# A change to a kernel

A Trainium2 kernel in Tile. Each change is traced through the code before it is run; then its result is given, and at the end why.

## The inputs

From the reference program:

~~~python
D_MODEL = 1024
BATCH = 1
SEQ = 256
DEPTH = 2
HEAD_DIM = 64
ROPE_THETA = 10000.0
EPS = 1e-6
NEG = -1e30
TINY = 1e-30
FORCE_SCORE = 1e9
DIL_PAIRS = ((128, 1), (512, 4), (2048, 16))
N_DIL = 3
A_HEADS_PER_GROUP = 8
A_HEADS = N_DIL * A_HEADS_PER_GROUP
A_BLOCK = 128
A_OUT = A_HEADS_PER_GROUP * HEAD_DIM
B_Q_HEADS = 8
B_KV_HEADS = 2
B_GQA = B_Q_HEADS // B_KV_HEADS
CMP_LEN = 32
CMP_STRIDE = 16
CMP_HIDDEN = 256
SEL_LEN = 64
N_SELECT = 16
WIN = 512
B_BLOCK = 128
B_OUT = B_Q_HEADS * HEAD_DIM
D_FF = 2816
CONV_W = 3
A_QKV = 3 * A_HEADS * HEAD_DIM
B_QD = B_Q_HEADS * HEAD_DIM
B_KV = 3 * 2 * B_KV_HEADS * HEAD_DIM
B_GATE = 3 * B_Q_HEADS
MERGE = 2 * D_MODEL
N_IN = A_QKV + B_QD + B_KV + B_GATE + MERGE
IN_SPLITS = (A_QKV, A_QKV + B_QD, A_QKV + B_QD + B_KV, A_QKV + B_QD + B_KV + B_GATE)
kernel_name = 'hybrid_dilated_nsa_convffn'
_drawn_inputs = setup_inputs
def setup_inputs(seed: int = 0) -> dict:
    key = jax.random.key(seed)
    ks = jax.random.split(key, 18)
    def nrm(k, shape, fan):
        return jax.random.normal(k, shape, jnp.float32) * fan ** -0.5
    def gain(k, shape):
        return 1.0 + 0.01 * jax.random.normal(k, shape, jnp.float32)
    return {
        'x': jax.random.normal(ks[0], (BATCH, SEQ, D_MODEL), jnp.float32),
        'norm_mix_g': gain(ks[1], (DEPTH, D_MODEL)),
        'w_in': nrm(ks[2], (DEPTH, D_MODEL, N_IN), D_MODEL),
        'a_q_g': gain(ks[3], (DEPTH, HEAD_DIM)),
        'a_k_g': gain(ks[4], (DEPTH, HEAD_DIM)),
        'b_q_g': gain(ks[5], (DEPTH, HEAD_DIM)),
        'b_k_g': gain(ks[6], (DEPTH, 3, HEAD_DIM)),
        'cmp_pos': 0.02 * jax.random.normal(ks[7], (DEPTH, 2, CMP_LEN, HEAD_DIM), jnp.float32),
        'cmp_w1': nrm(ks[8], (DEPTH, 2, CMP_LEN * HEAD_DIM, CMP_HIDDEN), CMP_LEN * HEAD_DIM),
        'cmp_w2': nrm(ks[9], (DEPTH, 2, CMP_HIDDEN, HEAD_DIM), CMP_HIDDEN),
        'w_proj_a': nrm(ks[10], (DEPTH, A_OUT, D_MODEL), A_OUT),
        'w_proj_b': nrm(ks[11], (DEPTH, B_OUT, D_MODEL), B_OUT),
        'w_out': nrm(ks[12], (DEPTH, D_MODEL, D_MODEL), D_MODEL),
        'norm_ffn_g': gain(ks[13], (DEPTH, D_MODEL)),
        'w_up': nrm(ks[14], (DEPTH, D_MODEL, 2 * D_FF), D_MODEL),
        'conv_w': nrm(ks[15], (DEPTH, CONV_W, D_FF), CONV_W),
        'conv_b': 0.01 * jax.random.normal(ks[16], (DEPTH, D_FF), jnp.float32),
        'w_down': nrm(ks[17], (DEPTH, D_FF, D_MODEL), D_FF),
    }
def setup_inputs(seed=0):
    import zlib
    import numpy as np
    out = dict(_drawn_inputs(seed))
    spreads = {}
    factors = {'norm_mix_g': 8.0,
     'a_q_g': 8.0,
     'a_k_g': 8.0,
     'b_q_g': 8.0,
     'b_k_g': 8.0,
     'cmp_pos': 8.0,
     'norm_ffn_g': 5.255,
     'conv_b': 7.788}
    for name, (base, spread) in spreads.items():
        noise = np.random.default_rng([zlib.crc32(name.encode()), seed]).standard_normal(out[name].shape)
        drawn = base * np.exp(spread * noise) if base else spread * noise
        out[name] = __import__('jax').numpy.asarray(drawn.astype(out[name].dtype))
    for name, factor in factors.items():
        out[name] = (out[name] * factor).astype(out[name].dtype)
    return out
~~~

## The kernel

This version passes the check below. Parts that the changes do not touch are left out, as marked.

~~~python
from collections import deque
from contextlib import ExitStack
import numpy as np
import concourse.bass as bass
import concourse.tile as tile
from concourse import mybir
from concourse._compat import with_exitstack
from concourse.masks import make_identity
F32 = mybir.dt.float32
F32R = mybir.dt.float32r
BF16 = mybir.dt.bfloat16
AF = mybir.ActivationFunctionType
ALU = mybir.AluOpType
AX = mybir.AxisListType
PSUM = bass.MemoryType.PSUM
P = 128
D = 1024
S = 256
DEPTH = 2
DFF = 2816
NFT = DFF // P
EPS = 1e-6
NEG = -1e30
TINY = 1e-30
C_GELU = 0.7978845608028654
UW = 2048
A_SEGS = [(kind, hp, g) for hp in range(4) for kind in "qkv" for g in range(3)]
MERGE_AT = (1, 2, 3, 5)
W1_AT = (5, 6, 8, 10)
ORDER = np.concatenate(
    [np.arange(32) * 4 + r for r in (0, 1, 2, 3)] + [P + np.arange(32) * 4 + r for r in (3, 2, 1, 0)])
HALF = (np.concatenate([ORDER[0:64], ORDER[192:256]]), np.concatenate([ORDER[128:192], ORDER[64:128]]))
# ... lines 33 to 52 left out
N_UNITS = len(layer_units())
FFN_AT = [u[0] for u in layer_units()].index("up")
def _unit_width(u):
    if u[0] == "in" and u[1] == "c11":
        return 4 * 280
    return UW
# ... lines 59 to 69 left out
        def tiles(w):
            k, n = w.shape
            return w.reshape(k // P, P, n).transpose(1, 0, 2).reshape(P, -1)
# ... lines 73 to 92 left out
def shape_tables():
    half = 32
    inv = (np.float32(10000.0) ** (-np.arange(half, dtype=np.float32) / np.float32(half))).astype(np.float32)
    def cs(pos):
        ang = pos.astype(np.float32)[:, None] * inv[None, :]
        c, s = np.cos(ang).astype(np.float32), np.sin(ang).astype(np.float32)
        return np.concatenate([c, c], 1), np.concatenate([-s, s], 1)
# ... lines 100 to 102 left out
    ropec = np.stack([np.tile(cc, (8, 1)), np.tile(sc, (8, 1))], 1)
    def mask(q, k, d=0):
        dist = q[:, None] - k[None, :]
        ok = dist >= 0
        if d:
            ok &= (dist % d == 0) & (dist // d <= P)
        return np.where(ok, 0.0, NEG).astype(np.float32)
    t0, t1 = ORDER[:P], ORDER[P:]
# ... lines 111 to 119 left out
def by_residue(ap, t):
    r = ap.rearrange("p a (i r) -> p a r i", r=4)
    if t == 0:
        return r
    a = [list(z) for z in r.ap]
    off = r.offset + 3 * a[2][0]
    a[2][0] = -a[2][0]
    return bass.AP(tensor=r.tensor, offset=off, ap=a)
def swap_halves(ap):
    r = ap.rearrange("p h (u d) -> p h u d", u=2)
    a = [list(z) for z in r.ap]
    off = r.offset + a[2][0]
    a[2][0] = -a[2][0]
    return bass.AP(tensor=r.tensor, offset=off, ap=a)
@with_exitstack
def block_kernel(ctx, tc, xo_in, ws, g_norm, g_rope, pos, w2, conv, rope_c, ropec_c, mask_c, misc_c, out):
    nc = tc.nc
    V, A, G, T = nc.vector, nc.scalar, nc.gpsimd, nc.tensor
    com = ctx.enter_context(tc.tile_pool(name="com", bufs=1))
    acc_p = ctx.enter_context(tc.tile_pool(name="acc", bufs=3, space=PSUM))
    att_p = ctx.enter_context(tc.tile_pool(name="att", bufs=5, space=PSUM))
    def acc():
        t = acc_p.tile([P, 512], F32, name="acc")
        return t
    def att():
        t = att_p.tile([P, 512], F32, name="att")
        return t
    x = com.tile([P, 9, S], F32, name="x")
    warm = com.tile([P, 32], F32, name="warm")
    G.memset(warm, 0.0)
    gain = com.tile([P, 2 * DEPTH, 8], F32, name="gain")
    ones = com.tile([P, P], F32, name="ones")
    G.memset(ones, 1.0)
    ident = com.tile([P, P], F32, name="ident")
# ... lines 154 to 157 left out
    perm = com.tile([P, 2, P], F32, name="perm")
    masks = com.tile([P, 1152], F32, name="masks")
    misc = com.tile([P, 96], F32, name="misc")
    ropec = com.tile([P, 2, 64], F32, name="ropec")
    cossin = com.tile([P, 2, 2, 64], F32, name="cossin")
# ... lines 163 to 175 left out
    def after(i, j):
        tc.add_manual_dep(i.ins if hasattr(i, "ins") else i, (j.ins if hasattr(j, "ins") else j).name,
                          mybir.DependencyInfo(mybir.DependencyClass.NoSync, mybir.DependencyReason.DATA), reason="order")
    def load_half(i, c0, w):
        raw = com.tile([P, UW // 2], F32, name="raw", bufs=5)
        nc.sync.dma_start(raw[:, :w], ws[i][:, c0:c0 + w])
        return raw[:, :w]
    def ffn_turn(i):
        ffn_n = i % N_UNITS - FFN_AT
        return ffn_n % 3 == 0
    def prepare(upto):
        while nxt[0] < len(units) and nxt[0] <= upto:
# ... lines 188 to 198 left out
            if u[:3] == ("in", "c11", 1):
                hi, lo = [attn_pool[0].tile([P, UW], F32R, name=n, tag=tag, bufs=1) for n, tag in
                          (("hi1", "bigA"), ("lo1", "bigT"))]
            else:
                hi = pool.tile([P, UW], F32R, name="hi", bufs=nb)
                lo = pool.tile([P, UW], F32R, name="lo", bufs=nb)
            step = w // 4 if (i, w // 4) in early else w // 2
            for c0 in range(0, w, step):
# ... lines 207 to 211 left out
                def halve(i=i, h=hi[:, c], l=lo[:, c], r=raw):
                    copies[i] = A.copy(h, r)
                    if i in gate and (i == 3 or i in seen):
                        after(copies[i], gate[i])
                    seen.add(i)
                    diff = V.tensor_sub(l, r, h.bitcast(F32))
                    if i == 3:
                        after(diff, gate["fin"])
                pend.append((i, halve))
            split[i] = (hi, lo)
            nxt[0] += 1
    pend = deque()
    def flush(upto):
        while pend and pend[0][0] <= upto:
            pend.popleft()[1]()
    def next_unit(ahead=2):
        i = ui[0]
        ui[0] += 1
        flush(i)
        prepare(i + ahead - 1)
        flush(i)
        if ahead != 2 or units[i][1] in ("up", "down", "out") :
            flush(i + ahead - 1)
        return split.pop(i)
    side = deque()
    active = []
    chains = []
    def advance(gens, g):
        try:
            next(g)
        except StopIteration:
            gens.remove(g)
    def start(g):
        chains.append(g)
        advance(chains, g)
    def tick(depth=5):
        if pend:
            pend.popleft()[1]()
        for g in list(chains):
            advance(chains, g)
        for g in list(active):
            advance(active, g)
        if side and len(active) < depth:
            active.append(side.popleft())
            advance(active, active[-1])
    def drain():
        while side or active or chains:
            tick()
    def mm3(o, a_hi, a_lo, b_hi, b_lo, first, last):
        T.matmul(o, a_hi, b_hi, start=first, stop=False)
        T.matmul(o, a_lo, b_hi, start=False, stop=False)
        T.matmul(o, a_hi, b_lo, start=False, stop=last)
    def split_evac(hi, lo, src):
        A.copy(hi, src)
        V.tensor_sub(lo, src, hi.bitcast(F32))
    sums = {}
    def new_u(pool=com, name="hT"):
        u = pool.tile([P, 2, 8, S], F32R, name=name)
        sums.clear()
        return u
    def feed(u, m, gi, permute, src=None):
# ... lines 273 to 287 left out
        if m == 0:
            sums["acc"] = com.tile([P, S], F32, name="acc2", bufs=1)
        sq = sums["acc"] if m == 0 else com.tile([P, S], F32, name="sq", bufs=2)
# ... lines 291 to 296 left out
        fin = com.tile([P, S], F32, name="fin", bufs=1)
# ... lines 298 to 305 left out
    def first_squares(src):
        for m in range(0, 8, 2):
            sq = com.tile([P, 2, S], F32, name="sq2", bufs=4)
            gate[3] = A.activation(sq, src[:, m:m + 2], AF.Square)
            after(gate[3], copies[1])
            if m:
                V.tensor_add(sq, sq, sums["acc"])
            sums["acc"] = sq
        sums["fin"] = com.tile([P, S], F32, name="fin", bufs=1)
        gate["fin"] = V.tensor_add(sums["fin"], sq[:, 0], sq[:, 1])
    def rstd_col(late=False):
        ps = att()
        for t in range(2):
            T.matmul(ps[:, t:t + 1], sums["fin"][:, t * P:(t + 1) * P], ones[:, 0:1], start=True, stop=True)
        r = com.tile([P, 4, 2], F32, name="rstd", bufs=2)
        V.tensor_scalar(r[:, 0], ps[:, 0:2], 1.0 / D, EPS, op0=ALU.mult, op1=ALU.add)
        V.tensor_scalar(r[:, 1], ps[:, 0:2], 4.0 / D, 4.0 * EPS, op0=ALU.mult, op1=ALU.add)
        G.tensor_tensor(r[:, 2:4], r[:, 0:2], mhalf[:, 0:4].rearrange("p (a t) -> p a t", a=2), op=ALU.pow)
        if not late:
            diagonal(r)
        return r
    def diagonal(r):
        sums["dg"] = com.tile([P, S], F32, name="dg", bufs=1)
        for t in range(2):
            A.activation(sums["dg"][:, t * P:(t + 1) * P], ident, AF.Copy, scale=r[:, 2, t:t + 1])
    def rstd_row(r=None):
        if r is not None:
            diagonal(r)
        ps = att()
        T.matmul(ps[:, 0:S], ones, sums["dg"], start=True, stop=True)
        rb = com.tile([P, S], F32, name="rb", bufs=1)
        A.copy(rb, ps[:, 0:S])
        return rb
    def run(mms, hooks={}):
        for i, f in enumerate(mms):
            if i in hooks:
                hooks[i]()
            f()
    def feat_major(o, hi, lo, src, ms, nk):
        todo = []
        for k in range(nk):
            todo += [(o, hi[:, k, ms], src[:, 0, k], k == 0, False), (o, hi[:, k, ms], src[:, 1, k], False, False),
                     (o, lo[:, k, ms], src[:, 0, k], False, k == nk - 1)]
        return [lambda a=a: T.matmul(a[0], a[1], a[2], start=a[3], stop=a[4]) for a in todo]
    def attention_layer(l, pool, hT):
        def rsqrt8(o, ss, n, up):
            V.tensor_scalar(ss, ss, up / 64.0, up * EPS, op0=ALU.mult, op1=ALU.add)
            gate["pow"] = G.tensor_tensor(o, ss, mhalf[:, :n], op=ALU.pow)
        qS = pool.tile([P, 2, 4, S], F32R, name="qS")
        tabs = pool.tile([P, 2, 2, 5, 64], F32, name="tabs")
        gr = pool.tile([P, 2, 6, 64], F32, name="gr", tag="pt", bufs=4)
        post = pool.tile([P, 2, 16], F32, name="post")
        w2t = pool.tile([P, 2, 2, 64], F32, name="w2t")
        def rope_loads(queue):
            if l == 0:
                load = queue.dma_start(cossin, rope_c.rearrange("p (a t d) -> p a t d", a=2, t=2))
                after(load, copies[1])
            load = queue.dma_start(gr, bass.AP(tensor=g_rope.tensor, offset=g_rope.offset + l * 768, ap=[[0, P], [1, 768]])
                                   .rearrange("p (a k d) -> p a k d", a=2, k=6))
            if l == 0:
                after(load, copies[1])
        def other_loads():
            nc.sync.dma_start(post, pos[l].rearrange("p (a j) -> p a j", a=2))
            nc.sync.dma_start(w2t, w2[l].rearrange("p (a b d) -> p a b d", a=2, b=2))
            if l == 0:
                nc.sync.dma_start(ropec, ropec_c.rearrange("p (a d) -> p a d", a=2))
                nc.sync.dma_start(misc[:, 0:72], misc_c)
        def table(k0, k1):
            for a in range(2):
                i = G.tensor_tensor(tabs[:, a, :, k0:k1], cossin[:, a, :, None, :].to_broadcast([P, 2, k1 - k0, 64]),
                                    gr[:, a, None, k0:k1, :].to_broadcast([P, 2, k1 - k0, 64]), op=ALU.mult)
                if l == 0 and k0 < 3:
                    after(i, gate["pow"])
        if l:
            rope_loads(nc.sync)
            other_loads()
            table(3, 5)
        tabc = pool.tile([P, 2, 64], F32, name="tabc")
        qscA = pool.tile([P, 2, 4, 3, 2], F32, name="qscA")
        qscH = pool.tile([P, 2, 4, 2, 2], F32, name="qscH")
        qscB = pool.tile([P, 2, 8], F32, name="qscB")
        bigF = pool.tile([P, 2, 16, 2, 16], F32, name="F", tag="bigF", bufs=1)
        def big(n, tag):
            t = pool.tile([P, 2, 4, S], F32R, name=n, tag=tag, bufs=1)
            return t
        gs = pool.tile([P, 2, 3, 8], F32, name="gs")
        kS = pool.tile([P, 2, 4, S], F32R, name="kS")
        vB = pool.tile([P, 2, 2, P], F32, name="vB")
        kraw = pool.tile([P, 2, 2, P], F32, name="kraw", tag="qraw", bufs=4)
        craw = pool.tile([P, 2, 4, 64], F32, name="craw", tag="pt", bufs=4)
        oT = {}
        qkT, vA = {}, {}
        nrm = {}
        def scaled(dst, src, t, r=slice(0, P)):
            return A.activation(dst, src, AF.Copy, scale=nrm["col"][r, 2, t:t + 1])
        ready = {"b": 0, "o": 0, "t": 0, 0: 0, 1: 0, 2: 0, 3: 0}
        def rope_run(raw, kind, t, nh, ksc, fin, pre=None):
            t1 = pool.tile([P, 8, 64], F32, name="t1", bufs=4)[:, :nh]
            A.activation(t1, raw, AF.Square)
            yield
            ss = pool.tile([P, 2, 8], F32, name="rss", bufs=4)
            V.tensor_reduce(ss[:, 0, :nh], t1, axis=AX.X, op=ALU.add)
            rk = ss[:, 1, :nh] if ksc is None else ksc
            rsqrt8(rk, ss[:, 0, :nh], nh, 1.0 if ksc is None else 64.0)
            yield
            for _ in range(3 if ksc is None else 0):
                yield
            if ksc is None:
                V.tensor_tensor(raw, raw, rk[:, :, None].to_broadcast([P, nh, 64]), op=ALU.mult)
            t2 = pool.tile([P, 8, 64], F32, name="t2", bufs=1)[:, :nh]
            V.tensor_tensor(t1, raw, tabs[:, 0, t, kind, None, :].to_broadcast([P, nh, 64]), op=ALU.mult)
            V.tensor_tensor(t2.rearrange("p h (u d) -> p h u d", u=2), swap_halves(raw),
                            tabs[:, 1, t, kind].rearrange("p (u d) -> p u d", u=2)[:, None].to_broadcast([P, nh, 2, 32]),
                            op=ALU.mult)
            V.tensor_add(t1, t1, t2)
            if pre:
                pre(t1)
            yield
            yield
            fin(t1)
        def chunk_in(c, ncols, post_fn):
            ps = [acc(), acc()]
            un = {}
            def unit(kh):
                un[kh] = [z[:, :4 * ncols].rearrange("p (k n) -> p k n", k=4)
                          for z in next_unit(1 if c == "c10" and kh == 1 else 2)]
            def mms(kh, t, ks, first, last):
                for k in ks:
                    tok = slice(t * P, (t + 1) * P)
                    mm3(ps[t][:, :ncols], hT[:, 0, kh * 4 + k, tok], hT[:, 1, kh * 4 + k, tok], un[kh][0][:, k],
                        un[kh][1][:, k], first and k == ks[0], last and k == ks[-1])
            if c == "c11":
                unit(0)
                if l == 0:
                    G.tensor_copy(tabs[:, :, 0, :, 0:1], nrm["col"][:, 2:4, None, 0:1].to_broadcast([P, 2, 5, 1]))
                    table(3, 5)
                for t in range(2):
                    for kh in range(2):
                        if t == 0 and kh == 1:
                            unit(1)
                        mms(kh, t, range(4), kh == 0, kh == 1)
                        if kh == 1:
                            post_fn(t, ps[t])
                        tick()
                return
            for kh in range(2):
                unit(kh)
                if c == "c10" and kh == 1 and l == 0:
                    first_squares(x[:, 1:9])
                    rope_loads(A)
                if c == "c10" and kh == 0:
                    for k in range(4):
                        for t in range(2):
                            mms(0, t, [k], k == 0, False)
                        if k % 2:
                            tick()
                    continue
                for t in range(2):
                    mms(kh, t, range(4), kh == 0, kh == 1)
                    if kh == 1 and (c != "c10" or t == 1):
                        if c == "c10":
                            nrm["col"] = rstd_col(True)
                            post_fn(0, ps[0])
                        post_fn(t, ps[t])
                    tick()
                if c in range(9) and 2 * c + kh in W1_AT:
                    w1_unit(W1_AT.index(2 * c + kh))
        def post_c10(t, ps):
            scaled(craw[:, t], ps[:, 0:256].rearrange("p (a d) -> p a d", d=64), t)
            scaled(kraw[:, t, 0], ps[:, 256:384], t)
            gate[4 + l * N_UNITS] = scaled(vB[:, t, 0], ps[:, 384:512], t)
            rope_b(0, t)
        def post_c11(t, ps):
            scaled(kraw[:, t, 1], ps[:, 0:128], t)
            scaled(vB[:, t, 1], ps[:, 128:256], t)
            A.activation(gs[:, t], ps[:, 256:280].rearrange("p (a h) -> p a h", a=3), AF.Tanh,
                         scale=nrm["col"][:, 3, t:t + 1])
            V.tensor_scalar(gs[:, t], gs[:, t], 0.5, 0.5, op0=ALU.mult, op1=ALU.add)
            rope_b(1, t)
        def rope_b(b, t):
            box = {}
            def pre(r):
                box["rd"] = pool.tile([P, 2, 2, 64], F32, name="rd", bufs=2)
                V.tensor_copy(box["rd"], r[:, 0:2, None, :].to_broadcast([P, 2, 2, 64]))
            def fin(r):
                rd = box["rd"]
                ps = att()
                for kv in range(2):
                    T.transpose(ps[:, kv * P:(kv + 1) * P], rd[:, kv].rearrange("p a d -> p (a d)"), ident)
                tok = slice(t * P, (t + 1) * P)
                split_evac(kS[:, 0, 2 * b:2 * b + 2, tok], kS[:, 1, 2 * b:2 * b + 2, tok],
                           ps[:, :256].rearrange("p (a q) -> p a q", a=2))
                ready["b"] += 1
            start(rope_run(kraw[:, t, b].rearrange("p (h d) -> p h d", d=64), 3 + b, t, 2, None, fin, pre))
        def post_bq(t, ps):
            raw = pool.tile([P, 8, 64], F32, name="qraw", bufs=4)
            scaled(raw, ps.rearrange("p (h d) -> p h d", d=64), t)
            def fin(r):
                p2 = att()
                for s in range(4):
                    T.transpose(p2[:, s * P:(s + 1) * P], r[:, 2 * s:2 * s + 2].rearrange("p a d -> p (a d)"), ident)
                tok = slice(t * P, (t + 1) * P)
                v = p2.rearrange("p (a q) -> p a q", a=4)
                rows = (slice(0, 64), slice(64, P))
                for a in range(2):
                    A.copy(qS[rows[a], a, :, tok], v[rows[a]])
                for a in range(2):
                    V.tensor_sub(qS[rows[1 - a], a, :, tok], v[rows[a]], qS[rows[a], a, :, tok].bitcast(F32))
                ready["b"] += 1
            start(rope_run(raw, 2, t, 8, qscB[:, t], fin))
        def post_a(c):
            segs = A_SEGS[4 * c:4 * c + 4]
            runs = []
            for i, (kind, hp, g) in enumerate(segs):
                if runs and runs[-1][0] == kind and runs[-1][1] == hp:
                    runs[-1][4] += 1
                else:
                    runs.append([kind, hp, g, i, 1])
            def post(t, ps):
                tok = slice(t * P, (t + 1) * P)
                raw = None
                for kind, hp, g, i, n in runs:
                    src = ps[:, i * P:(i + n) * P]
                    gs_ = list(range(g, g + n))
                    if kind == "v":
                        if hp not in vA:
                            vA[hp] = pool.tile([P, 2, 3, P], F32, name="vA", bufs=2)
                        if g == 0:
                            scaled(vA[hp][:, t, 0], src[:, 0:P], t)
                        if g + n > 1:
                            g1 = max(g, 1)
                            s3 = src.rearrange("p (a d) -> p a d", d=P)[:, g1 - g:]
                            for half in range(2):
                                r = slice(64 * (half ^ t), 64 * (half ^ t) + 64)
                                scaled(vA[hp][r, half, g1:g + n], s3[r], t, r)
                        continue
                    if (kind, hp) not in qkT:
                        qkT[kind, hp] = pool.tile([P, 3, S], F32, name="qkT", bufs=4)
                    dst = qkT[kind, hp]
                    raw = pool.tile([P, 8, 64], F32, name="qraw", bufs=4)
                    scaled(raw[:, :2 * n], src.rearrange("p (h d) -> p h d", d=64), t)
                    ksc = None if kind == "k" else qscA[:, t, hp, g:g + n].rearrange("p a b -> p (a b)")
                    def fin(r, dst=dst, g=g, n=n, kind=kind, hp=hp):
                        p2 = att()
                        for s in range(n):
                            T.transpose(p2[:, s * P:(s + 1) * P],
                                        r[:, 2 * s:2 * s + 2].rearrange("p a d -> p (a d)"), ident)
                        p2 = p2[:, :n * P].rearrange("p (a q) -> p a q", a=n)
                        if g == 0:
                            A.copy(dst[:, 0, tok], p2[:, 0])
                        if g + n > 1:
                            g1 = max(g, 1)
                            for half in range(2):
                                b = 64 * (half ^ t)
                                A.copy(dst[:, g1:g + n, half * P + b:half * P + b + 64], p2[:, g1 - g:, b:b + 64])
                                if kind == "q":
                                    G.tensor_copy(qscH[b:b + 64, half, hp, g1 - 1:g + n - 1],
                                                  qscA[b:b + 64, t, hp, g1:g + n])
                        ready[hp] += n
                    start(rope_run(raw[:, :2 * n], 0 if kind == "q" else 1, t, 2 * n, ksc, fin))
            return post
        def rev2(ap):
            a = [list(z) for z in ap.ap]
            off = ap.offset + a[-1][0]
            a[-1][0] = -a[-1][0]
            return bass.AP(tensor=ap.tensor, offset=off, ap=a)
        def col_pair(o, mms, first, last):
            for i, (out_ap, v, p) in enumerate(mms):
                for h in range(2):
                    r = slice(64 * h, 64 * h + 64)
                    T.matmul(out_ap(o[r]), v(h), p[h], start=first and i == 0, stop=last and i == len(mms) - 1)
        def transposed(pt, b0, b1):
            p2 = att()
            for i in range(b0, b1):
                T.transpose(p2[:, (i - b0) * P:(i - b0 + 1) * P], pt[:, i * P:(i + 1) * P], ident)
            n = b1 - b0
            e = pool.tile([P, 4, P], F32, name="pT", bufs=5)
            A.copy(e[:, 0:n], p2[:, :n * P].rearrange("p (a q) -> p a q", a=n))
            return e
        free = {"pt": 4, "pT": 5}
        def take(tag, n):
            while free[tag] < n:
                yield
            free[tag] -= n
        def give(tag, n):
            free[tag] += n
        def job_a(hp):
# ... lines 593 to 595 left out
            mx = pool.tile([P, 2, 7], F32, name="mx", bufs=2)
            nb = pool.tile([P, 2, 4], F32, name="nb", bufs=2)
            ds = pool.tile([P, 2, 4], F32, name="ds", bufs=2)
            dr = pool.tile([P, 2, 4], F32, name="dr", bufs=2)
            rows = [slice(0, 64), slice(64, P)]
            lo, up = rows
            yield from take("pt", 2)
            pts = []
            def maxes(src, a, c, o, w, scale, m):
                V.tensor_tensor_reduce(out=pts[a][:, o:o + w], in0=src[:, c:c + w], in1=masks[:, o:o + w], scale=scale,
                                       scalar=-3e38, op0=ALU.add, op1=ALU.max, accum_out=mx[:, a, m:m + 1])
            def qk_seq():
                s0 = [att(), att()]
                for q0, k1, c0 in ((0, P, 0), (P, S, P)):
                    for a in range(2):
                        T.matmul(s0[a][:, c0:c0 + k1], qT[rows[a], 0, q0:q0 + P], kT[rows[a], 0, 0:k1],
                                 start=True, stop=True)
                return s0
            def qk_dil():
                s1 = [att(), att()]
                for half in range(2):
                    tok = slice(half * P, (half + 1) * P)
                    for g in (1, 2):
                        c0 = (2 * half + g - 1) * P
                        for a in range(2):
                            T.matmul(s1[a][:, c0:c0 + P], qT[rows[a], g, tok], kT[rows[a], g, tok],
                                     start=True, stop=True)
                return s1
            def max_seq(s0):
                for a in range(2):
                    pt = pool.tile([P, 896], F32, name="pt", bufs=4)
                    pts.append(pt)
                    maxes(s0[a], a, 0, 0, P, qscA[:, 0, hp, 0, a:a + 1], 0)
                    maxes(s0[a], a, P, P, S, qscA[:, 1, hp, 0, a:a + 1], 3)
            def max_dil(s1):
                for a in range(2):
                    for half in range(2):
                        for g in (1, 2):
                            i = 2 * half + g - 1
                            maxes(s1[a], a, i * P, 384 + i * P, P, qscH[:, half, hp, g - 1, a:a + 1], 3 * half + g)
# ... lines 636 to 661 left out
            yield
            yield from take("pT", 2)
            e = [transposed(pts[a], 0, 4) for a in range(2)]
            yield
            o = att()
            def vh(t, g):
                return lambda h: va[:, t, g, 64 * h:64 * h + 64]
            def halved(half):
                def f(z):
                    z = z[:, 0:S].rearrange("p (s c) -> p s c", c=64)
                    return z[:, 0:4:3] if half == 0 else z[:, 1:3]
                return f
            def half_p(i, half):
                v = [e[h][:, i].rearrange("p (s c) -> p s c", c=64) for h in range(2)]
                return v if half == 0 else [rev_seg(z) for z in v]
            col_pair(o, [(lambda z: z[:, 0:S], vh(0, 0), [e[h][:, 0:2].rearrange("p a q -> p (a q)") for h in range(2)]),
                         (lambda z: z[:, P:S], vh(1, 0), [e[h][:, 2] for h in range(2)]),
                         (halved(0), vh(0, 1), half_p(3, 0))], True, False)
            give("pT", 2)
            yield from take("pT", 2)
            e = [transposed(pts[a], 4, 7) for a in range(2)]
            give("pt", 2)
            yield
            col_pair(o, [(halved(0), vh(0, 2), half_p(0, 0)), (halved(1), vh(1, 1), half_p(1, 1)),
                         (halved(1), vh(1, 2), half_p(2, 1))], False, True)
            give("pT", 2)
            yield
            split_evac(oT["a"][:, 0, hp], oT["a"][:, 1, hp], o[:, 0:S])
        def rev_seg(ap):
            a = [list(z) for z in ap.ap]
            off = ap.offset + a[1][0]
            a[1][0] = -a[1][0]
            return bass.AP(tensor=ap.tensor, offset=off, ap=a)
        def job_b(hp, t):
            while ready["b"] < 6:
                yield
            yield
            nk = P * (t + 1)
            tok = slice(t * P, (t + 1) * P)
            kv = hp // 2
            mx = pool.tile([P, 2, 4], F32, name="mxb", bufs=4)
            d = pool.tile([P, 2, 2, 2], F32, name="db", bufs=6)
            e = []
            def qk(a):
                s = att()
                for i in range(2):
                    T.matmul(s[:, :2 * nk].rearrange("p (b k) -> p b k", b=2), qS[:, a, hp, tok], kS[:, i, kv:4:2, 0:nk],
                             start=i == 0, stop=i == 1)
                return s
            def softmax(a, s):
                pt = pool.tile([P, 896], F32, name="pt", bufs=4)
                for b in range(2):
                    V.tensor_tensor_reduce(out=pt[:, b * nk:(b + 1) * nk], in0=s[:, b * nk:(b + 1) * nk],
                                           in1=masks[:, 896 * t:896 * t + nk],
                                           scale=qscB[:, t, 2 * hp + a:2 * hp + a + 1],
                                           scalar=-3e38, op0=ALU.add, op1=ALU.max, accum_out=mx[:, a, b:b + 1])
                V.tensor_scalar(mx[:, a, 2:4], mx[:, a, 0:2], -1.0, None, op0=ALU.mult)
                for b in range(2):
                    A.activation(pt[:, b * nk:(b + 1) * nk], pt[:, b * nk:(b + 1) * nk], AF.Exp,
                                 bias=mx[:, a, 2 + b:3 + b], accum_out=d[:, 0, b, a:a + 1])
                return pt
            def normalize(a, pt):
                V.reciprocal(d[:, 1, :, a], d[:, 0, :, a])
                V.tensor_tensor(d[:, 1, :, a], d[:, 1, :, a], gs[:, t, 1:3, 2 * hp + a], op=ALU.mult)
                for b in range(2):
                    V.tensor_scalar(pt[:, b * nk:(b + 1) * nk], pt[:, b * nk:(b + 1) * nk], d[:, 1, b, a:a + 1], None,
                                    op0=ALU.mult)
            yield from take("pt", 1)
            s0 = qk(0)
            yield
            p0 = softmax(0, s0)
            s1 = qk(1)
            yield
            normalize(0, p0)
            p1 = softmax(1, s1)
            yield
            yield from take("pT", 2)
            e.append(transposed(p0, 0, 2 * (t + 1)))
            normalize(1, p1)
            yield
            e.append(transposed(p1, 0, 2 * (t + 1)))
            give("pt", 1)
            yield
            o = att()
            col_pair(o, [(lambda z: z[:, 0:P], lambda h, b=b, kt=kt: vB[:, kt, b, kv * 64:(kv + 1) * 64],
                          [e[h][:, b * (t + 1) + kt] for h in range(2)]) for b in range(2) for kt in range(t + 1)], True, True)
            give("pT", 2)
            yield
            V.tensor_copy(ob_all()[:, hp, tok], o[:, 0:P])
            ready["o"] += 1
        def ob_all():
            if "ob" not in hps:
                hps["ob"] = pool.tile([P, 4, S], F32, name="ob_all")
            return hps["ob"]
        Fc = {}
        hps = {}
        pad = pool.tile([P, 16], F32, name="pad")
        G.memset(pad, 0.0)
        def job_cmp1():
            for kv in range(2):
                dup = pool.tile([P, 2, 2, 2, 64], F32, name="cdup", tag="pT", bufs=5)
                for h in range(2):
                    V.tensor_copy(dup[:, h], craw[:, :, 2 * kv + h, None, :].to_broadcast([P, 2, 2, 64]))
                yield
                ps = att()
                for h in range(2):
                    for t in range(2):
                        T.transpose(ps[:, (2 * h + t) * P:(2 * h + t + 1) * P],
                                    dup[:, h, t].rearrange("p a d -> p (a d)"), perm[:, t])
                T2 = pool.tile([P, 2, 264], F32, name="T2", tag="pt", bufs=4)
                for u in range(2):
                    r = slice(64 * u, 64 * u + 64)
                    A.copy(T2[r, :, 1 - u:1 - u + S], ps[r].rearrange("p (h q) -> p h q", h=2))
                if kv == 0:
                    hps["F"] = bigF
                Fv = hps["F"][:, kv]
                G.memset(Fv[:, :, :, 15:16], 0.0)
                for h in range(2):
                    tv = T2[:, h, 1:1 + S].rearrange("p (c j u) -> p u j c", j=8, u=2)
                    for jh in range(2):
                        V.tensor_tensor(Fv[:, 8 * jh:8 * jh + 8, h, 0:15], tv[:, 0, :, jh:15 + jh],
                                        post[:, kv, 8 * jh:8 * jh + 8, None].to_broadcast([P, 8, 15]), op=ALU.add)
                Fc[kv] = Fv
                yield
        def w1_unit(w):
            while len(Fc) < 2:
                tick()
            if w == 0:
                hps["ps"] = att()
            ps = hps["ps"]
            for jp, half in enumerate(next_unit()):
                wv = half.rearrange("p (u v n) -> p u v n", u=2, v=2)
                for kv in range(2):
                    for u in range(2):
                        r = 64 * kv + 32 * u
                        jj = 4 * w + 2 * jp + u
                        T.matmul(ps[r:r + 32, 0:256], hps["F"][:, kv, jj].rearrange("p h c -> p (h c)"), wv[:, u, kv],
                                 start=jj < 2, stop=jj >= 14)
            if w < 3:
                return
            hid = pool.tile([P, 256], F32, name="hid", bufs=1)
            A.copy(hid, ps[:, 0:256])
            hps["hid"] = hid
            side.appendleft(job_cmp2())
        def job_cmp2():
            while ready["b"] < 6:
                yield
            ps = att()
            for i in range(2):
                T.transpose(ps[:, i * P:(i + 1) * P], hps["hid"][:, i * P:(i + 1) * P], ident)
            yield from take("pT", 2)
            gl = pool.tile([P, 4, P], F32, name="gl", tag="pT", bufs=5)
            x4 = gl[:, 0:2].rearrange("p a q -> p (a q)").rearrange("p (b w c) -> p b w c", b=4, w=2)
            A.copy(gl[:, 0:2], ps[:, :256].rearrange("p (a q) -> p a q", a=2))
            xg, hg = gl[:, 2], gl[:, 3]
            V.tensor_add(xg.rearrange("p (b c) -> p b c", b=4), x4[:, :, 0], x4[:, :, 1])
            V.tensor_tensor(hg, xg, xg, op=ALU.mult)
            V.tensor_scalar(hg, hg, 0.044715, 1.0, op0=ALU.mult, op1=ALU.add)
            V.tensor_tensor(hg, hg, xg, op=ALU.mult)
            A.activation(hg, hg, AF.Tanh, scale=C_GELU)
            yield
            V.scalar_tensor_tensor(xg, hg, 1.0, xg, op0=ALU.add, op1=ALU.mult)
            hr = pool.tile([P, 4, P], F32, name="hr", tag="pT", bufs=5)
            V.tensor_scalar(hr.rearrange("p b (h g c) -> p (b h) g c", h=2, g=4),
                            xg.rearrange("p (b c) -> p b c", c=16)[:, :, None, :].to_broadcast([P, 8, 4, 16]),
                            0.5, None, op0=ALU.mult)
            yield
            give("pT", 2)
            cs = pool.tile([P, 4, P], F32, name="cs", tag="vA", bufs=2)
            ps = att()
            for kv in range(2):
                for hh in range(2):
                    T.matmul(ps[:, kv * 64:(kv + 1) * 64], hr[:, 2 * hh + kv], w2t[:, kv, hh], start=hh == 0, stop=hh == 1)
            kc = cs[:, 2].rearrange("p (a d) -> p a d", a=2)
            A.copy(kc, ps[:, :P].rearrange("p (a d) -> p a d", a=2))
            ss = pool.tile([P, 2], F32, name="css")
            t1 = cs[:, 3].rearrange("p (a d) -> p a d", a=2)
            A.activation(t1[:, 0], kc[:, 0], AF.Square, accum_out=ss[:, 0:1])
            rsqrt8(ss[:, 1:2], ss[:, 0:1], 1, 1.0)
            V.tensor_scalar(kc[:, 0], kc[:, 0], ss[:, 1:2], None, op0=ALU.mult)
            V.tensor_tensor(t1[:, 0], kc[:, 0], tabc[:, 0], op=ALU.mult)
            V.tensor_tensor(t1[:, 1].rearrange("p (u d) -> p u d", u=2), swap_halves(kc[:, 0:1])[:, 0],
                            tabc[:, 1].rearrange("p (u d) -> p u d", u=2), op=ALU.mult)
            V.tensor_add(t1[:, 0], t1[:, 0], t1[:, 1])
            V.tensor_copy(t1[:, 1], t1[:, 0])
            yield
            ps = att()
            T.transpose(ps[:, :P], t1.rearrange("p a d -> p (a d)"), ident)
            kf = pool.tile([P, 2, P], F32R, name="kf", tag="hid", bufs=1)
            split_evac(kf[:, 0], kf[:, 1], ps[:, :P])
            vcb = pool.tile([P, 8, 64], F32, name="vcb", tag="vA", bufs=2)
            V.tensor_tensor(vcb, kc[:, 1:2, :].to_broadcast([P, 8, 64]), vbd[:, :, None].to_broadcast([P, 8, 64]), op=ALU.mult)
            yield
            yield from take("pt", 1)
            ps = att()
            pv = ps.rearrange("p (i t h c) -> p i t h c", i=2, t=2, h=8)
            for t in range(2):
                tok = slice(t * P, (t + 1) * P)
                for h in range(8):
                    T.matmul(pv[:, :, t, h], qS[:, h % 2, h // 2, tok], kf[:, :, h * 16:(h + 1) * 16], start=True, stop=True)
                yield
            es = pool.tile([P, 16, 16], F32, name="es", tag="pt", bufs=4)
            e4 = es.rearrange("p (t h) c -> p t h c", t=2)
            for t in range(2):
                V.tensor_tensor(e4[:, t], pv[:, 0, t], cmask[:, t, None, :].to_broadcast([P, 8, 16]), op=ALU.add)
            V.tensor_tensor(e4, e4, pv[:, 1], op=ALU.add)
            V.tensor_tensor(es, es, qscB.rearrange("p t h -> p (t h)")[:, :, None].to_broadcast([P, 16, 16]), op=ALU.mult)
            sm = pool.tile([P, 3, 16], F32, name="sm")
            V.tensor_reduce(sm[:, 0], es, axis=AX.X, op=ALU.max)
            V.tensor_tensor(es, es, sm[:, 0, :, None].to_broadcast([P, 16, 16]), op=ALU.subtract)
            A.activation(es, es, AF.Exp)
            for t in range(2):
                V.tensor_tensor(e4[:, t], e4[:, t], cvalid[:, t, None, :].to_broadcast([P, 8, 16]), op=ALU.mult)
            V.tensor_reduce(sm[:, 1], es, axis=AX.X, op=ALU.add)
            V.tensor_scalar(sm[:, 1], sm[:, 1], TINY, None, op0=ALU.max)
            V.reciprocal(sm[:, 2], sm[:, 1])
            V.tensor_tensor(sm[:, 2].rearrange("p (t h) -> p t h", t=2), sm[:, 2].rearrange("p (t h) -> p t h", t=2),
                            gs[:, :, 0, :], op=ALU.mult)
            V.tensor_tensor(es, es, sm[:, 2, :, None].to_broadcast([P, 16, 16]), op=ALU.mult)
            yield
            p2 = att()
            for t in range(2):
                T.transpose(p2[:, t * P:(t + 1) * P], e4[:, t].rearrange("p h c -> p (h c)"), ident)
            give("pt", 1)
            eT = pool.tile([P, S], F32, name="eT", tag="hid", bufs=1)
            V.tensor_copy(eT, p2[:, :S])
            yield
            while ready["o"] < 8:
                yield
            oT["b"] = big("oTb", "bigF")
            for i in range(2):
                p3 = att()
                for j in range(2):
                    hp = 2 * i + j
                    T.matmul(p3[:, j * S:(j + 1) * S], vcb[:, 2 * hp:2 * hp + 2].rearrange("p h d -> p (h d)"), eT,
                             start=True, stop=True)
                yield
                oc = hps["ob"][:, 2 * i:2 * i + 2]
                V.tensor_add(oc, oc, p3.rearrange("p (a q) -> p a q", a=2))
                split_evac(oT["b"][:, 0, 2 * i:2 * i + 2], oT["b"][:, 1, 2 * i:2 * i + 2], oc)
                ready["t"] += 1
        def job_tables():
            if l == 0:
                other_loads()
                for t in range(2):
                    V.tensor_copy(by_residue(perm[:, t:t + 1], t)[:, 0], ident.rearrange("p (r i) -> p r i", r=4))
            table(2, 3)
            yield
            table(0, 2)
            yield
            i = G.tensor_tensor(tabc, ropec, gr[:, :, 5, :], op=ALU.mult)
            after(i, gate["pow"])
        chunk_in("c10", 512, post_c10)
        chunk_in("c11", 280, post_c11)
        side.append(job_tables())
        side.append(job_cmp1())
        nrm["row"] = rstd_row(nrm["col"])
        if l == 0:
            V.tensor_copy(masks[:, 0:1], nrm["row"][:, 0:1])
            nc.sync.dma_start(masks, mask_c)
        oT["a"] = big("oTa", "bigA")
        chunk_in("bq", 512, post_bq)
        for hp in range(4):
            for t in range(2):
                side.append(job_b(hp, t))
        th = {}
        mT = None
        def merge(ab, m):
            if ab not in th:
                th[ab] = big("th" + ab, "bigT" if ab == "b" else "bigF").rearrange("p a b q -> p (a b) q").bitcast(F32)
            hi, lo = [z.rearrange("p (k n) -> p k n", k=8) for z in next_unit()]
            ps = acc()
            for mt in range(2):
                ms = slice(mt * P, (mt + 1) * P)
                for k in range(8):
                    o = ps[:, mt * S:(mt + 1) * S]
                    T.matmul(o, hi[:, k, ms], hT[:, 0, k], start=k == 0, stop=False)
                    T.matmul(o, hi[:, k, ms], hT[:, 1, k], start=False, stop=False)
                    T.matmul(o, lo[:, k, ms], hT[:, 0, k], start=False, stop=k == 7)
                tick()
            tv = th[ab][:, 2 * m:2 * m + 2]
            V.tensor_tensor(tv, ps.rearrange("p (a q) -> p a q", a=2), nrm["row"][:, None, :].to_broadcast([P, 2, S]), op=ALU.mult)
            A.activation(tv, tv, AF.Tanh, scale=0.5)
        done = 0
        for c in range(9):
            chunk_in(c, 512, post_a(c))
            while done < 4 and (c + 1) * 4 >= 9 * (done + 1):
                side.append(job_a(done))
                done += 1
            if c in MERGE_AT:
                merge("b", MERGE_AT.index(c))
        for ab in "ba":
            if ab == "a":
                for m in range(4):
                    merge("a", m)
            for u in range(2):
                if ab == "a" and u == 0:
                    drain()
                while ready["t"] < 2:
                    tick()
                hi, lo = next_unit()
                hi = hi.rearrange("p (k n) -> p k n", k=4)
                lo = lo.rearrange("p (k n) -> p k n", k=4)
                if ab == "a" and u == 0:
                    mT = com.tile([P, 2, 8, S], F32R, name="hT")
                for mp in range(2):
                    ps = acc()
                    for mt in range(2):
                        ms = slice((2 * mp + mt) * P, (2 * mp + mt + 1) * P)
                        for k in range(4):
                            o = ps[:, mt * S:(mt + 1) * S]
                            T.matmul(o, hi[:, k, ms], oT[ab][:, 0, k], start=k == 0, stop=False)
                            T.matmul(o, hi[:, k, ms], oT[ab][:, 1, k], start=False, stop=False)
                            T.matmul(o, lo[:, k, ms], oT[ab][:, 0, k], start=False, stop=k == 3)
                    m0 = 4 * u + 2 * mp
                    tv = th[ab][:, m0:m0 + 2]
                    V.scalar_tensor_tensor(tv, tv, 1.0, ps.rearrange("p (a q) -> p a q", a=2), op0=ALU.add, op1=ALU.mult)
                    if ab == "b":
                        tick()
                    else:
                        V.tensor_add(tv, tv, th["b"][:, m0:m0 + 2])
                        split_evac(mT[:, 0, m0:m0 + 2], mT[:, 1, m0:m0 + 2], tv)
        return mT
    def out_proj(l, u, mT):
        for m in range(4):
            hi, lo = [z.rearrange("p (k n) -> p k n", k=8) for z in next_unit()]
            for mt in range(2):
                mm = 2 * m + mt
                ps = acc()
                run(feat_major(ps[:, :S], hi, lo, mT, slice(mt * P, (mt + 1) * P), 8))
                for t in range(2):
                    tok = slice(t * P, (t + 1) * P)
                    xs = by_residue(x[:, mm:mm + 1, tok], t)[:, 0]
                    old = xs if l else x[:, mm + 1, tok].rearrange("p (r i) -> p r i", r=4)
                    V.scalar_tensor_tensor(xs, ps[:, tok].rearrange("p (r i) -> p r i", r=4), 0.5, old,
                                           op0=ALU.mult, op1=ALU.add)
                feed(u, mm, 2 * l + 1, False)
        return u
    def ffn_up(l, pool, u, act):
        cw = pool.tile([P, NFT, 4], F32, name="cw")
        nc.sync.dma_start(cw, conv[l].rearrange("p (f i) -> p f i", i=4))
        box = {}
        def unit(hooks, first=False):
            hi, lo = [z.rearrange("p (k n) -> p k n", k=8) for z in next_unit(3)]
            p1 = acc()
            outs = [p1[:, 0:S], att()[:, 0:S] if first else p1[:, S:]]
            lists = [feat_major(outs[mt], hi, lo, u, slice(mt * P, (mt + 1) * P), 8) for mt in range(2)]
            if first:
                mms = [f for i in range(0, 24, 3) for ls in lists for f in ls[i:i + 3]]
            else:
                mms = lists[0] + lists[1]
            run(mms, hooks)
            return outs if first else [p1]
        def post_g(c, p1):
            z = pool.tile([P, 2, S], F32, name="z", bufs=3)
            g = pool.tile([P, 2, S], F32, name="g", bufs=2)
            rb = box["rb"][:, None, :].to_broadcast([P, 2, S])
            for i, z1 in enumerate(p1):
                n = 2 // len(p1)
                V.tensor_tensor(g[:, i * n:(i + 1) * n], z1.rearrange("p (a q) -> p a q", a=n), rb[:, :n], op=ALU.mult)
            for mt in range(2):
                f = 2 * c + mt
                A.activation(z[:, mt], g[:, mt], AF.Identity, bias=cw[:, f, 3:4], scale=cw[:, f, 2:3])
                V.scalar_tensor_tensor(z[:, mt, 1:], g[:, mt, :S - 1], cw[:, f, 1:2], z[:, mt, 1:],
                                       op0=ALU.mult, op1=ALU.add)
                V.scalar_tensor_tensor(z[:, mt, 2:], g[:, mt, :S - 2], cw[:, f, 0:1], z[:, mt, 2:],
                                       op0=ALU.mult, op1=ALU.add)
            A.activation(g, z, AF.Tanh, scale=0.5)
            V.scalar_tensor_tensor(z, g, 1.0, z, op0=ALU.add, op1=ALU.mult)
            G.tensor_tensor(z, z, rb, op=ALU.mult)
            box["z"] = z
        def second(c, pg):
            return {10: lambda: post_g(c, pg)}
        for c in range(11):
            if c == 0:
# ... lines 1037 to 1067 left out
    raw = [com.tile([P, UW // 2], F32, name="raw", bufs=5) for _ in range(2)]
    def quarters(j, n, eng):
        r = raw[j // 2][:, (j % 2) * 512:(j % 2 + n) * 512]
        for k in range(n):
            early[0, (j + k) * 512] = r[:, k * 512:(k + 1) * 512]
        eng.dma_start(r, ws[0][:, j * 512:(j + n) * 512])
# ... lines 1074 to 1077 left out
    mhalf = com.tile([P, 16], F32, name="mhalf")
# ... lines 1079 to 1090 left out
    for l in range(DEPTH):
        with tc.tile_pool(name=f"attn{l}", bufs=1, reuse_waits="tile") as pool:
            attn_pool[0] = pool
            mT = attention_layer(l, pool, hT)
        with tc.tile_pool(name=f"ffn{l}", bufs=1, reuse_waits="tile") as pool:
            ffn_pool[0] = pool
            u = new_u(pool, "u")
            act = pool.tile([P, 2, NFT, S], F32R, name="act")
            pad = pool.tile([P, 16], F32, name="pad")
# ... lines 1100 to 1104 left out
def kernel(**inp):
    import concourse.bacc as _bacc
    from concourse.bass_utils import run_bass_kernel_spmd as _run
    inp = {k: np.asarray(v) for k, v in inp.items()}
    f = np.float32
# ... lines 1110 to 1124 left out
    for name, a in host:
        a = np.ascontiguousarray(a)
        arrays[f"in_{name}_dram"] = a
        args.append(nc.dram_tensor(f"in_{name}_dram", a.shape, mybir.dt.from_np(a.dtype), kind="ExternalInput").ap())
    args.append(nc.dram_tensor("out_0_dram", (D, S), F32, kind="ExternalOutput").ap())
# ... lines 1130 to 1134 left out
~~~

## The check

Each version is built for the chip and then run in the instruction-level simulator with its race detector on. The run must end, and the outputs must be finite and agree with the reference within bounds. A version can fail by a data race, a semaphore race, a deadlock, NaN or inf, wrong values, a read of memory that it has not written, or a refusal by the build. The simulator fills memory that was never written with NaN and refuses most reads of bytes that still belong to an earlier tile. Tile gives a tile its slot at its first write; tiles of one tag take their slots in the order in which the code first writes them, while other ready work may be reordered; a deadlock over slots is found when the kernel is built.

## Change 1, to the kernel above

~~~diff
--- before.py
+++ after.py
@@ -392,7 +392,7 @@
         kS = pool.tile([P, 2, 4, S], F32R, name="kS")
         vB = pool.tile([P, 2, 2, P], F32, name="vB")
         kraw = pool.tile([P, 2, 2, P], F32, name="kraw", tag="qraw", bufs=4)
-        craw = pool.tile([P, 2, 4, 64], F32, name="craw", tag="pt", bufs=4)
+        craw = pool.tile([P, 2, 4, 64], F32, name="craw")
         oT = {}
         qkT, vA = {}, {}
         nrm = {}
@@ -914,7 +914,6 @@
         chunk_in("c10", 512, post_c10)
         chunk_in("c11", 280, post_c11)
         side.append(job_tables())
-        side.append(job_cmp1())
         nrm["row"] = rstd_row(nrm["col"])
         if l == 0:
             V.tensor_copy(masks[:, 0:1], nrm["row"][:, 0:1])
@@ -945,6 +944,8 @@
         done = 0
         for c in range(9):
             chunk_in(c, 512, post_a(c))
+            if c == 0:
+                side.appendleft(job_cmp1())
             while done < 4 and (c + 1) * 4 >= 9 * (done + 1):
                 side.append(job_a(done))
                 done += 1
~~~

### Trace

1. The diff in order.
   - Hunk 1: `craw` leaves tag "pt" (four slots) for its own slot of 2*4*64*4 = 2048 bytes per partition.
   - Hunk 2: `side.append(job_cmp1())` after c11 goes away.
   - Hunk 3: after `chunk_in(0)`, `side.appendleft(job_cmp1())`. The job touches tags "pT" (`cdup`), "pt" (`T2`), one `att` bank per kv, and `bigF`.

2. `craw`: `post_c10` writes all of it through `scaled(craw[:, t], ...)` for t = 0 and 1, and `cdup` reads it later under the same name. Shape and operands are unchanged. Growth is 2 KiB and the pool total cannot be formed because parts are left out. The data path closes.

3. Does `F` still arrive before use? `w1_unit` first runs at 2c+kh = 5 (c=2, kh=1) and spins on `while len(Fc) < 2: tick()`. In layer 0 `post` and `perm` come from `job_tables`, which still runs first; in layer 1 they are written before it. In program order `F` is written before the W1 matmuls, and `oT["b"]` takes `bigF` much later. This closes.

4. Which jobs now overlap `job_cmp1`? Ticks are counted.
   - bq has 4 ticks: `job_tables` starts on tick 1 and ends on tick 3, so `gr` can leave "pt".
   - Eight `job_b` are then queued. The c=0 chunk has 4 ticks, and each starts one job: b0, b1, b2, b3.
   - `ready["b"]` reaches 6 at c0 tick 3. The last bq chain starts before bq tick 4, reduces there, multiplies at c0 tick 1, yields at tick 2 and runs `fin` at tick 3. The `rope_b` chains end by c0 tick 2.
   - c0 tick 3: b0, b1 and the new b2 pass the ready loop and yield.
   - c0 tick 4: b0, b1, b2 each take one "pt" credit and write `s0 = qk(0)`; b3 starts.

5. c1 tick 1: b0, b1, b2 each write `p0 = softmax(0, s0)` (three "pt" slots) and `s1 = qk(1)`. b3 takes the fourth credit and writes s0. `active` has 4 entries, below 5, so `job_cmp1` starts and writes `cdup`. Unread `att` tiles: s1 of b0, b1, b2 and s0 of b3, four of five banks.

6. c1 tick 2, in program order:
   - b0's `p1 = softmax(1, s1)` takes the fourth "pt" slot and frees its s1.
   - b1's p1 and b2's p1 need a fifth and a sixth slot.
   - b3 has p0 (a seventh), then writes its own s1.
   - `job_cmp1` executes `ps = att()`, four transposes, then `T2` with tag "pt": an eighth. It has no `take("pt", ...)`.

   The rope `fin` in this tick also takes an `att` tile, but its copies go to `qkT`, so that bank comes back without "pt".

7. Is the wait for "pt" harmless? Holders are p0(b0), p1(b0), p0(b1), p0(b2). p0(b0) is last read by `transposed(p0, 0, 2 * (t + 1))` at c1 tick 3, which writes a fresh `p2 = att()`. p1(b0) and the other p0 tiles also end in `transposed`. Every release of "pt" therefore needs an `att` bank.

8. Which tiles hold `att` then?
   - s1(b1) waits for the fifth "pt" tile.
   - s1(b2) waits for the sixth.
   - s0(b3) waits for the seventh.
   - s1(b3) waits for a "pt" tile later still.
   - ps(`job_cmp1`) is read only by `A.copy(T2[...], ps[...])`, which waits for the eighth.

   That makes five, and the pool has `bufs=5`. The `p2` for p0(b0) is later in `att` order than all of them. Reordering ready work does not help: the s writes and the ps transposes need no "pt" slot, `att` tiles are first written in code order, and no remaining `att` reader can proceed.

9. Does the count contradict the passing code? There the four credits limit the score tiles to s1(b1), s1(b2), s0(b3), s1(b3), and a fifth `job_b` stops in `take("pt", 1)` before `qk(0)`. One bank remains for `p2`, so p0(b0) drains. `job_cmp1` ran before any `job_b` there. The moved ps uses exactly that last bank.

10. Remaining places: "pT" holds `cdup` plus at most four tiles under `take`, which is five, and `cdup` needs only ps to be freed, so that tag is not the fault. `appendleft` puts the job ahead of b4, and it starts because one active place is open. `V` and `A` operands of the job are as before.

11. Weighing: values and initialisation hold. The cycle is "pt" full of p tiles that need `att`, and `att` full of score tiles and ps that need "pt". It follows from program order and slot counts on every schedule, so the build should report a deadlock over slots before simulation.

Verdict before the run: it deadlocks (chance of passing: 5 in 100).

### Result

The version deadlocked.

~~~text
DeadlockException: Deadlock detected!
Tile pt_759 (needed by I-760, InstCustomDveAnt from kernel.py::714) is waiting for a slot of tag 'pt' (without tag= or offset=, a tile's tag is its name) of pool 'attn0' (bufs=4); all of that tag's slots are held by pt_687, pt_696, pt_705, pt_749.
Tile att_830 (needed by I-831, InstMatmult from kernel.py::551) is waiting for a slot of tag 'att' (without tag= or offset=, a tile's tag is its name) of pool 'att' (bufs=5); all of that tag's slots are held by att_702, att_711, att_716, att_781, att_784.
Tile t1_890 (needed by I-891, InstActivation from kernel.py::404) is waiting for a slot of tag 't1' (without tag= or offset=, a tile's tag is its name) of pool 'attn0' (bufs=4); all of that tag's slots are held by t1_591, t1_626, t1_630, t1_817.
Tile qraw_1618 (needed by I-1619, InstActivation from kernel.py::400) is waiting for a slot of tag 'qraw' (without tag= or offset=, a tile's tag is its name) of pool 'attn0' (bufs=4); all of that tag's slots are held by qraw_1172, qraw_1232, qraw_1580, qraw_888.
Tile raw_1733 (needed by I-1734, InstDMACopy from kernel.py::181) is waiting for a slot of tag 'raw' (without tag= or offset=, a tile's tag is its name) of pool 'com' (bufs=5); all of that tag's slots are held by raw_1153, raw_1155, raw_1462, raw_1464, raw_1731.
If the tiles on a line above must be live at the same time, raise bufs= for their tag or give some of them another tag.
  line 1131, in kernel: with tile.TileContext(nc) as tc:
~~~

## Trying a fix

Steps 6 to 8 found this: pt_759 waits on four held "pt" slots, att_830 on five held banks. `T2` lacks the credit that `job_b` takes. The repair tried here lets `job_cmp1` wait before `ps = att()`, keeping its new place and the separate `craw`.

~~~diff
--- before.py
+++ after.py
@@ -759,4 +759,5 @@
         G.memset(pad, 0.0)
         def job_cmp1():
+            yield from take("pt", 1)
             for kv in range(2):
                 dup = pool.tile([P, 2, 2, 2, 64], F32, name="cdup", tag="pT", bufs=5)
@@ -784,4 +785,5 @@
                 Fc[kv] = Fv
                 yield
+            give("pt", 1)
         def w1_unit(w):
             while len(Fc) < 2:
~~~

The job now gets its credit at c1 tick 4, after b0 gives one, so its first `ps` comes at the first merge tick. The bank is left for `transposed`, and p0(b2) and p0(b3) drain before `T2`. `cdup` plus four credited tiles still fit five "pT" slots. `F` is complete before `w1_unit(0)`. Risks are a later `b4` shifting `job_a` against "qkT", and the 2 KiB of `craw`, whose pool total cannot be formed; both look modest. Chance of passing: 82 in 100.

The patched version passed the check.

The run confirms that both slot waits are gone and that `craw`'s extra 2 KiB fits; the patched version was not run on a chip. The patch cures the fault. It gives up the overlap of `job_cmp1` with all four credited `job_b`: until b0's `give`, the job waits. No run tested the forecast's ticks alone. `cdup` still takes "pT" without a credit; the counted peak of five fits, so no `take` is needed there as the credits stand.

## Why change 1 failed

The rule comes from the stated check: a tile gets its slot at its first write, and tiles of one tag are first written in code order. So a tile that takes no credit can still stand between the credited tiles and the bank that would free them. Before the change, `job_cmp1` had written its tiles before any `job_b` took a "pt" credit, which protected `T2` and its `ps`.

On a chip. The build stops while the instructions are being ordered, so no program exists and nothing reaches a chip.

The trace in hindsight. The verdict before the run was right, by the right cause. Steps 6 to 8 decided it, and the message bears them out. The reported sixth "att" tile is likely a `fin` of `post_a` at c1 tick 3, which `chains` run before b0's `transposed`; step 8 named only the later `p2`, and the cycle is the same. Step 2 left the pool total open because of left-out lines; the patched version keeps `craw` in its own slot and passes, so that doubt closes.

To carry over. When a job is moved to start beside jobs that share its tags, count its tiles against the credits the others take, and check whether a tile it fills can be read only into a tile of a tag that is already full. That closes a cycle when the holders of the full tag can be released only through a slot of the pool that the filled tile occupies, and no slot of that pool is left or can come free without the full tag.
